# Two-layer modulated mixer and feed-forward network with residual layer norms

A Trainium2 kernel in raw Bass for eight cores, and a series of changes to it. Each change is traced through the code, then its result is given.

The kernel works through phases M and F of two layers, with tiles of 512 tokens held feature-major in SBUF. Weights pass through a six-slot ring, `WR`: Pool DMAs cast them from fp32, or SP DMAs load bf16 copies that `cast_one` or `w_get` wrote to `wb_d` earlier. PE accumulates in PSUM banks 0 to 5 through `nextbank`, while banks 6 and 7 hold layer-norm sums; ACT, DVE and Pool do the elementwise work, and the norm of one tile is queued in `later` and stepped through during the next. Many buffers share arena bytes, and `Region` objects with per-engine and per-DMA semaphore counts order each write against earlier accesses of the same bytes, and each read against earlier writes.

## The inputs

The reference program's inputs, by name, type and shape, before any split over the cores:

~~~text
x: float32 [16, 2048, 2048]
c: float32 [16, 2048]
w_mod: float32 [2, 2048, 12288]
b_mod: float32 [2, 12288]
w_in: float32 [2, 2048, 3584]
w_pool: float32 [2, 4, 128, 128]
ls_pool: float32 [2, 512]
conv_w: float32 [2, 31, 768]
conv_b: float32 [2, 768]
ln_conv_g: float32 [2, 768]
ln_conv_b: float32 [2, 768]
w_sgu: float32 [2, 6, 128, 128]
b_sgu: float32 [2, 6, 128]
ln_sgu_g: float32 [2, 768]
ln_sgu_b: float32 [2, 768]
w_out: float32 [2, 2048, 2048]
ln_mix_g: float32 [2, 2048]
ln_mix_b: float32 [2, 2048]
w_ff1: float32 [2, 2048, 8192]
w_ff2: float32 [2, 8192, 2048]
ln_ff_g: float32 [2, 2048]
ln_ff_b: float32 [2, 2048]
~~~

## The kernel

This version passes the check below. Parts that the changes do not touch are left out, as marked.

~~~python
import numpy as np
import concourse.bass as bass
import concourse.mybir as mybir
from concourse.bass_utils import run_bass_kernel_spmd
from contextlib import ExitStack
F32 = mybir.dt.float32
BF16 = mybir.dt.bfloat16
U8 = mybir.dt.uint8
I32 = mybir.dt.int32
F32R = mybir.dt.float32r
AF = mybir.ActivationFunctionType
ALU = mybir.AluOpType
D = 2048
KC = 16
T = 512
L_ALL = 2
SEQ = 2048
NSLOT = 44
SLOTE = 8192
ALPHA = (2.0 * L_ALL) ** 0.25
EPS = 1e-5
EPSM = EPS / (ALPHA * ALPHA)
NCORES = 8
NGC = 192
NTILE = 8
NR = 6
PHASES = [("M", 0), ("F", 0), ("M", 1), ("F", 1)]
class Sem:
    def __init__(self, h):
        self.h = h
        self.count = 0
class Region:
    _all = {}
    def __init__(self, space, lo, hi, name=""):
        self.space, self.lo, self.hi, self.name = space, lo, hi, name
        self.w = None
        self.r = {}
        self._ov = None
        self._ver = -1
        Region._all.setdefault(space, []).append(self)
    def overlaps(self):
        lst = Region._all[self.space]
        if self._ver != len(lst):
            self._ov = [o for o in lst if o.lo < self.hi and self.lo < o.hi]
            self._ver = len(lst)
        return self._ov
class Eng:
    def __init__(self, h, sem, is_pe=False):
        self.h, self.sem, self.is_pe = h, sem, is_pe
        self.known = {}
class K:
    def __init__(self, nc, es):
        self.nc, self.es = nc, es
        self.eng = {}
        for name, h in (("pe", nc.tensor), ("act", nc.scalar), ("dve", nc.vector),
                        ("pool", nc.gpsimd), ("sp", nc.sync)):
            self.eng[name] = Eng(h, self.newsem("e_" + name), is_pe=(name == "pe"))
    def newsem(self, name):
        return Sem(self.es.enter_context(self.nc.semaphore(name)))
    def _waits(self, E, reads, writes):
        deps = {}
        def add(tk):
            s, v = tk
            if deps.get(s, 0) < v:
                deps[s] = v
# ... lines 66 to 82 left out
    def op(self, eng, fn, reads=(), writes=(), inc=True):
        E = self.eng[eng]
        self._waits(E, reads, writes)
        ins = fn()
        v = E.sem.count + 1
        if inc:
            ins.then_inc(E.sem.h, 1)
            E.sem.count += 1
        for R in reads:
            if R.r.get(E.sem, 0) < v:
                R.r[E.sem] = v
        for R in writes:
            R.w = (E.sem, v)
            R.r = {}
        return ins
    def dma(self, q, out, in_, reads, writes, sem, **kw):
        E = self.eng[q]
        self._waits(E, reads, writes)
        ins = E.h.dma_start(out=out, in_=in_, **kw)
        ins.then_inc(sem.h, 16)
        sem.count += 16
        for R in reads:
            R.r[sem] = sem.count
        for R in writes:
            R.w = (sem, sem.count)
            R.r = {}
        return ins
    def dmas(self, q, pairs, reads, writes, sem):
        E = self.eng[q]
        self._waits(E, reads, writes)
        for out, in_ in pairs:
            E.h.dma_start(out=out, in_=in_).then_inc(sem.h, 16)
            sem.count += 16
        for R in reads:
            R.r[sem] = sem.count
        for R in writes:
            R.w = (sem, sem.count)
            R.r = {}
class Buf:
    def __init__(self, arena_ap, lo, nbytes, name):
        self.a, self.lo, self.nbytes, self.name = arena_ap, lo, nbytes, name
        self.reg = Region("sb", lo, lo + nbytes, name)
        self._subs = {}
    def v(self, dt, lo=0, n=None):
        esz = 4 if dt in (F32, I32, F32R) else (2 if dt == BF16 else 1)
        if n is None:
            n = (self.nbytes - lo) // esz
        return self.a[:, self.lo + lo:self.lo + lo + n * esz].bitcast(dt)
    def sub(self, lo, nbytes):
        key = (lo, nbytes)
        if key not in self._subs:
            self._subs[key] = Region("sb", self.lo + lo, self.lo + lo + nbytes, f"{self.name}[{lo}]")
        return self._subs[key]
NMS = 12
SLOT_COLS = [8192, 8192, 8192, 6144, 6144, 8192, 8192, 4096] + [8192] * 36
MOD_AFTER = {"M": [2, 5, 0, 6], "F": [18, 25]}
def _mod_plan():
    plan = {("M", 0, 0): [9, 10, 8, 11]}
    for t in range(6):
        plan[("M", 0, 1 + t)] = [12 + 2 * t, 13 + 2 * t]
    for t in range(6):
        plan[("F", 0, 2 + t)] = [24 + 2 * t, 25 + 2 * t]
        plan[("M", 1, t)] = [36 + 2 * t, 37 + 2 * t]
    return plan
def _cast_plan():
    plan, keep = {}, {}
    f0 = [NMS + s for s in range(32)]
    pre = f0[3::8]
    for i, g in enumerate(pre):
        plan[("M", 0, 2 + i)] = [g]
    for i, g in enumerate(g for g in f0 if g not in pre):
        keep[g] = (0, 1, 1, 2, 2, 3, 3)[i % 7]
    l1 = [NSLOT + s for s in range(NMS)]
    f1 = [NSLOT + NMS + s for s in range(32)]
    for i, g in enumerate(g for j, g in enumerate(f1) if j % 2):
        keep[g] = i % 4
    l1 += f1[0::2]
    for ti, n in ((3, 2), (4, 6), (5, 7), (6, 7), (7, 6)):
        plan[("F", 0, ti)], l1 = l1[:n], l1[n:]
    assert not l1
    for g in range(NMS):
        keep[g] = 0
    return plan, keep
def build_program():
    nc = bass.Bass("TRN2", target_bir_lowering=False)
    ntok = NTILE * T
    def dram(name, shape, dt, kind):
        return nc.dram_tensor(name, shape, dt, kind=kind).ap()
    x_d = dram("x", [ntok, D], F32, "ExternalInput")
    y_d = dram("y", [ntok, D], F32, "ExternalOutput")
    wsl_d = dram("wsl", [L_ALL * NSLOT * 128, SLOTE], F32, "ExternalInput")
    wmod_d = dram("wmod", [NGC // 4 * 128, 8192], F32, "ExternalInput")
    bmod_d = dram("bmod", [128, NGC], F32, "ExternalInput")
    c2_d = dram("c2", [128, 32], F32, "ExternalInput")
    NPP = L_ALL * (24 * 8 + 6 * 3 + 4 + 16 * 4 + 12)
# ... lines 178 to 180 left out
    wst_d = dram("wst", [128, L_ALL * 6 * 128], F32, "ExternalInput")
    wb_d = dram("wb", [L_ALL * NSLOT * 128, SLOTE], BF16, "Internal")
    HW = 32 + SEQ
    hb_d = dram("hb", [L_ALL * 2 * 6 * 128, HW], BF16, "Internal")
    xs_d = [None] + [dram(f"xs{i}", [NTILE * 128, KC * T], F32, "Internal") for i in range(1, 4)]
    Region._all = {}
    es = ExitStack()
    with es:
        k = K(nc, es)
        ARENA = 212800
        arena_t = es.enter_context(nc.sbuf_tensor("arena", [128, ARENA], U8))
        arena = arena_t[:, :]
        psum_t = es.enter_context(nc.psum_tensor("ps", [128, 8 * 512], F32))
        psum = psum_t[:, :]
        banks = [psum[:, i * 512:(i + 1) * 512] for i in range(8)]
        bank_r = [Region("ps", i * 2048, (i + 1) * 2048, f"bank{i}") for i in range(8)]
        rr = [0]
        def nextbank():
            i = rr[0] % 6
            rr[0] += 1
            return banks[i], bank_r[i]
        SUMB, SQB = 6, 7
        cur = [0]
        def alloc(name, nbytes):
            lo = (cur[0] + 63) // 64 * 64
            cur[0] = lo + nbytes
            assert cur[0] <= ARENA, (name, cur[0])
            return Buf(arena, lo, nbytes, name)
        HT = alloc("hT", 16384)
        PRE = alloc("pre", 32768)
        U0 = (cur[0] + 63) // 64 * 64
        cur[0] = U0 + 65536
        WR = [alloc(f"wr{i}", 8192) for i in range(NR)]
        uo = [U0]
        def ualloc(name, nbytes):
            lo = (uo[0] + 63) // 64 * 64
            uo[0] = lo + nbytes
            assert uo[0] <= U0 + 65536, (name, uo[0] - U0)
            return Buf(arena, lo, nbytes, name)
        YT = ualloc("yT", 16384)
        AT = ualloc("aT", 2 * 528 * 4)
        PT = ualloc("ptmp", 2 * 528 * 4)
        NR4 = 6
        VLN = Buf(arena, AT.lo, 4 * 768 * 2, "vln")
        assert PT.lo + PT.nbytes - AT.lo >= 4 * 768 * 2
        VG = Buf(arena, PRE.lo + 6 * 2048, 4 * 768 * 4, "vg")
        XT = [ualloc(f"xt{i}", 2048) for i in range(7)]
        XB = ualloc("xb", 4 * 2048)
        HC = Buf(arena, XB.lo, 3 * 1024, "hcT")
        CW = ualloc("cw", 24 * 8 * 32 * 2)
        WMT = ualloc("wmt", 6 * 128 * 2)
        WPB = ualloc("wpb", 4 * 128 * 2)
        B2 = ualloc("b2", 6 * 128 * 4)
        WST32 = Buf(arena, XB.lo, 3072, "wst32")
        BSR = Buf(arena, XB.lo + 3072, 3072, "bsr")
        WP32 = Buf(arena, XB.lo + 6144, 2048, "wp32")
        H1 = Buf(arena, U0, 65536, "h1T")
        WMB = [Buf(arena, PRE.lo, 16384, "wmb0"), Buf(arena, PRE.lo + 16384, 16384, "wmb1"), HT]
        XN = WR[0:4]
        XI = alloc("xi", 4 * 2048)
        R4 = [Buf(arena, XI.lo, 4352, "r4_0"), Buf(arena, XB.lo + 3072, 4352, "r4_1")]
        R4 += [Buf(arena, PRE.lo + i * 4352, 4352, f"r4_{i + 2}") for i in range(NR4 - 2)]
        XR = alloc("xr", 4 * 2048)
        XO = alloc("xo", 2 * 2048)
        ACC = alloc("acc", 2 * 2048)
        ONE32 = alloc("one32", 512)
        TMPA = alloc("tmpa", 2048)
        FT = alloc("ft", 2 * 2048)
# ... lines 249 to 251 left out
        ONEB = alloc("oneb", 256)
        PP = alloc("pp", NPP * 4)
        MOD2 = alloc("mod2", NGC * 2 * 4)
        DER = alloc("der", 4 * L_ALL * 32 * 4)
        INVC = alloc("invc", 4 * 16 * 4)
        AHALO = alloc("ahalo", 4 * 16 * 4)
        SMALL = alloc("small", 512)
        EPSB = alloc("eps", 16)
        BMD = alloc("bmd", NGC * 4)
        CSTAT = alloc("cstat", KC * 32 * 2)
        C2 = Buf(arena, FT.lo, 128, "c2")
        ONESF = ONE32
        IOTA = Buf(arena, FT.lo + 1024, 64, "iota")
        IOTF = Buf(arena, FT.lo + 1088, 64, "iotf")
# ... lines 266 to 273 left out
        assert o == NPP
        def ppv(nm, l, i0=0, n=1):
            o, per = ppo[nm]
            a = o + l * per + i0
            return PP.v(F32)[:, a:a + n]
# ... lines 279 to 330 left out
        cw = CW.v(BF16).rearrange("p (g m) -> p g m", m=32)
        def prr(kc):
            return PRE.sub(kc * 2048, 2048)
        def hr(kc):
            return HT.sub(kc * 1024, 1024)
        def yr(kc):
            return YT.sub(kc * 1024, 1024)
        def h1r(j):
            return H1.sub(j * 1024, 1024)
        def hcr(c):
            return HC.sub(c % 3 * 1024, 1024)
        def atr(s):
            return AT.sub(s * 2112, 2112)
        def xir(s):
            return XI.sub(s * 2048, 2048)
        def xrr(s):
            return XR.sub(s * 2048, 2048)
        def xor_(s):
            return XO.sub(s * 2048, 2048)
        def vgr(s):
            return VG.sub(s * 3072, 3072)
        def smr(s):
            return SMALL.sub(s * 128, 128)
        def ftr(s):
            return FT.sub(s * 2048, 2048)
        for buf, src in ((C2, c2_d), (BMD, bmod_d), (PP, pp_d)):
# ... lines 357 to 361 left out
        def mod_all(l, m):
            gc = l * 96 + m * 16
            return mod2[:, gc * 2:(gc + 16) * 2].rearrange("p (k b) -> p k b", b=2)
        def modr(l, m):
            return MOD2.sub((l * 96 + m * 16) * 8, 128)
        def dr(idx, l):
            return DER.sub((idx * L_ALL + l) * 128, 128)
        def dv(idx, l):
            a = (idx * L_ALL + l) * 32
            return der[:, a:a + 32].rearrange("p (k b) -> p k b", b=2)
        def dsc(idx, l, kc, b):
            a = (idx * L_ALL + l) * 32 + kc * 2 + b
            return der[:, a:a + 1]
        def shv(l, m, kc, b):
            a = (l * 96 + m * 16 + kc) * 2 + b
            return mod2[:, a:a + 1]
# ... lines 378 to 390 left out
        def mod_fold():
            if not modq:
                return
            grp = modq.pop(0)
            bank, bankr = nextbank()
            for c4 in range(4):
                k.op("pe", lambda c4=c4, bank=bank: nc.tensor.matmul(
                    bank[:, c4 * 2:c4 * 2 + 2], lhsT=modt[:, c4 * 128:(c4 + 1) * 128], rhs=selb,
                    start=True, stop=True), [MODT, I4.reg], [bankr], inc=(c4 == 3))
            gc = grp * 4
            k.op("dve", lambda bank=bank, gc=gc: nc.vector.tensor_tensor(
                out=mod2[:, gc * 2:gc * 2 + 8].rearrange("p (c b) -> p c b", b=2),
                in0=bank[:, 0:8].rearrange("p (c b) -> p c b", b=2),
                in1=BMD.v(F32)[:, gc:gc + 4].unsqueeze(2).to_broadcast([128, 4, 2]), op=ALU.add),
                [bankr, BMD.reg], [MOD2.sub(gc * 8, 32)])
            l, m, q = grp // 24, (grp % 24) // 4, grp % 4
            if q == 3 and m in (1, 4):
                idx = S1M if m == 1 else S1F
                k.op("dve", lambda: nc.vector.tensor_scalar(out=dv(idx, l), in0=mod_all(l, m), scalar1=1.0,
                                                           scalar2=None, op0=ALU.add), [modr(l, m)], [dr(idx, l)])
            if q == 3 and m in (2, 5):
                idx = GMA if m == 2 else GFA
                k.op("dve", lambda: nc.vector.tensor_scalar(out=dv(idx, l), in0=mod_all(l, m), scalar1=1.0 / ALPHA,
                                                           scalar2=None, op0=ALU.mult), [modr(l, m)], [dr(idx, l)])
        stream = []
        for it in items:
            ph, l, ti = it
            mods = dict(zip(MOD_AFTER[ph], mod_plan.get(it, [])))
            for s in (0, 1, 2, 5, 3, 4, 6, 7, 8, 9, 10, 11) if ph == "M" else range(12, 44):
                stream += [("w", l, s, h, ti) for h in range(1 if s == 7 else 2)]
                if s in mods:
                    stream += [("mod", mods[s], h) for h in range(2)]
        st = {"issued": 0, "taken": 0}
        def half(s, h):
            n = SLOT_COLS[s] // (1 if s == 7 else 2)
            return slice(h * n, (h + 1) * n), n
        def w_issue():
            i = st["issued"]
            key = stream[i]
            rb_ = WR[i % NR]
            if key[0] == "mod":
                _, g, h = key
                k.dma("pool", rb_.v(BF16), wmod_d[g * 128:(g + 1) * 128, h * 4096:(h + 1) * 4096], [], [rb_.reg],
                      ringsem_sw[i % NR], max_dma_last_dim=8192)
            else:
                _, l, s, h, ti = key
                g = l * NSLOT + s
                cols, n = half(s, h)
                rows = slice(g * 128, (g + 1) * 128)
                if ti <= keep_at.get(g, -1):
                    k.dma("pool", rb_.v(BF16)[:, 0:n], wsl_d[rows, cols], [], [rb_.reg], ringsem_sw[i % NR],
                          max_dma_last_dim=8192)
                else:
                    assert R_slot[g, h].w is not None
                    k.dma("sp", rb_.v(BF16)[:, 0:n], wb_d[rows, cols], [R_slot[g, h]], [rb_.reg], ringsem[i % NR])
            st["issued"] += 1
        def w_get(*key, hold=0):
            i = st["taken"]
            assert stream[i][:len(key)] == key, (stream[i], key)
            while st["issued"] <= min(i + NR - 1 - hold, len(stream) - 1):
                w_issue()
            st["taken"] += 1
            if key[0] == "w":
                _, l, s, h, ti = stream[i]
                g = l * NSLOT + s
                if keep_at.get(g, -1) == ti:
                    cols, n = half(s, h)
                    k.dma("sp", wb_d[g * 128:(g + 1) * 128, cols], WR[i % NR].v(BF16)[:, 0:n], [WR[i % NR].reg],
                          [R_slot[g, h]], stsem[i % NR])
            return WR[i % NR]
        def mod_here(it, s):
            mods = dict(zip(MOD_AFTER[it[0]], mod_plan.get(it, [])))
            if s in mods:
                mod_fold()
                a = w_get("mod", mods[s], 0)
                mod_group(mods[s], a, w_get("mod", mods[s], 1, hold=1))
        casts = {"n": 0, "queue": [], "credit": 0.0, "rate": 0.0}
        def cast_tile(it, ticks):
            while casts["queue"]:
                cast_one()
            casts["queue"] = [(g, h) for g in cast_plan.get(it, []) for h in range(1 if g % NSLOT == 7 else 2)]
            casts["credit"], casts["rate"] = 0.0, len(casts["queue"]) / (0.75 * ticks)
        def cast_one():
            g, h = casts["queue"].pop(0)
            s = castsem[casts["n"] % 8]
            casts["n"] += 1
            cols, n = half(g % NSLOT, h)
            rows = slice(g * 128, (g + 1) * 128)
            E = k.eng["pool"]
            if E.known.get(s, 0) < s.count:
                E.h.wait_ge(s.h, s.count)
                E.known[s] = s.count
            k.dma("pool", wb_d[rows, cols], wsl_d[rows, cols], [], [R_slot[g, h]], s, max_dma_last_dim=8192)
        later = []
        def step(n=1):
            for _ in range(n):
                if later:
                    later.pop(0)()
        def tick(n=1):
            casts["credit"] = min(casts["credit"] + casts["rate"] * n, 2.0)
            if any(key[0] == "mod" for key in stream[st["taken"]:st["issued"] + 2]):
                return
            if casts["queue"] and casts["credit"] >= 1.0:
                casts["credit"] -= 1.0
                cast_one()
        def ln_stats(nfeat, eps_col, extra=None):
            inv = 1.0 / nfeat
            k.op("act", lambda: nc.scalar.activation(out=tmpa, in_=banks[SUMB], func=AF.Square, scale=inv),
                 [bank_r[SUMB]], [TMPA.reg])
            if extra:
                extra()
            k.op("dve", lambda: nc.vector.scalar_tensor_tensor(out=tmpa, in0=banks[SQB], scalar=inv, in1=tmpa,
                                                              op0=ALU.mult, op1=ALU.subtract),
                 [bank_r[SQB], TMPA.reg], [TMPA.reg])
            k.op("act", lambda: nc.scalar.activation(out=tmpa, in_=tmpa, func=AF.Sqrt,
                                                    bias=epsb[:, eps_col:eps_col + 1], scale=1.0),
                 [TMPA.reg, EPSB.reg], [TMPA.reg])
            k.op("dve", lambda: nc.vector.reciprocal(out=banks[SQB], in_=tmpa), [TMPA.reg], [bank_r[SQB]])
        xocnt = [0]
        def main_ln(it):
            ph, l, ti = it
            gname, bname = ("lnmg", "lnmb") if ph == "M" else ("lnfg", "lnfb")
            pi = PHASES.index((ph, l))
            lastp = pi == len(PHASES) - 1
            last = it == items[-1]
            def centre():
                k.op("act", lambda: nc.scalar.activation(out=ft[:, 0, :], in_=banks[SUMB], func=AF.Copy, scale=1.0 / D),
                     [bank_r[SUMB], TMPA.reg], [ftr(0)])
            def norm(kc):
                if last and kc % 2:
                    k.op("pool", lambda: nc.gpsimd.tensor_tensor(
                        out=pre[:, kc, :], in0=pre[:, kc, :], in1=ft[:, 0, :], op=ALU.subtract),
                        [prr(kc), ftr(0)], [prr(kc)])
                else:
                    k.op("dve", lambda: nc.vector.scalar_tensor_tensor(
                        out=pre[:, kc, :], in0=banks[SUMB], scalar=-1.0 / D, in1=pre[:, kc, :],
                        op0=ALU.mult, op1=ALU.add), [prr(kc), bank_r[SUMB]], [prr(kc)])
                k.op("dve", lambda: nc.vector.tensor_tensor(out=pre[:, kc, :], in0=banks[SQB], in1=pre[:, kc, :],
                                                           op=ALU.mult), [prr(kc), bank_r[SQB]], [prr(kc)])
                k.op("act", lambda: nc.scalar.activation(
                    out=pre[:, kc, :], in_=pre[:, kc, :], func=AF.Identity,
                    scale=ppv(gname, l, kc), bias=ppv(bname, l, kc)), [prr(kc), PP.reg], [prr(kc)])
            def store(q):
                k.dma("act", xs_d[pi + 1][ti * 128:(ti + 1) * 128, q * 2048:(q + 1) * 2048],
                      PRE.v(F32)[:, q * 2048:(q + 1) * 2048], [prr(q * 4 + j) for j in range(4)],
                      [R_xs[pi + 1, ti, q * 4 + j] for j in range(4)], presem[q])
            def put(kc):
                bank, bankr = nextbank()
                for tb in range(4):
                    k.op("pe", lambda tb=tb: nc.tensor.transpose(
                        bank[:, tb * 128:(tb + 1) * 128], pre[:, kc, tb * 128:(tb + 1) * 128], id32),
                        [prr(kc), ID32.reg], [bankr], inc=(tb == 3))
                s = xocnt[0] % 2
                xocnt[0] += 1
                k.op("act", lambda: nc.scalar.activation(out=xo[:, s, :], in_=bank, func=AF.Copy), [bankr], [xor_(s)])
                k.dma("sp", y_d[ti * T:(ti + 1) * T, kc * 128:(kc + 1) * 128].rearrange("(b p) f -> p b f", p=128),
                      xo[:, s, :].rearrange("p (b f) -> p b f", f=128), [xor_(s)], [R_y[ti, kc]], xosem[s])
            def one(kc):
                norm(kc)
                if lastp and kc >= 2:
                    put(kc - 2)
                if not lastp and kc % 4 == 1 and kc > 1:
                    store(kc // 4 - 1)
            out = [lambda: ln_stats(float(D), 1, centre if last else None)]
            out += [lambda kc=kc: one(kc) for kc in range(KC)]
            if lastp:
                out += [lambda: put(KC - 2), lambda: put(KC - 1)]
            else:
                out += [lambda: store(3)]
            return out
        def resid_evac(it, gidx, oc, bank, bankr):
            ph, l, ti = it
            b = ti * T // SEQ
            s = oc % 4
            res, resr = (XT[oc].v(F32), XT[oc].reg) if it[:2] == PHASES[0] else (xr_[:, s, :], xrr(s))
            k.op("dve", lambda: nc.vector.scalar_tensor_tensor(
                out=pre[:, oc, :], in0=bank, scalar=dsc(gidx, l, oc, b), in1=res,
                op0=ALU.mult, op1=ALU.add), [bankr, resr, dr(gidx, l)], [prr(oc)])
            sqd, sqr = (acc[:, 1, :], accr[1]) if oc == 0 else (ft[:, oc % 2, :], ftr(oc % 2))
            k.op("act", lambda: nc.scalar.activation(out=sqd, in_=pre[:, oc, :], func=AF.Square), [prr(oc)], [sqr])
            if oc == 1:
                k.op("pool", lambda: nc.gpsimd.tensor_tensor(out=acc[:, 0, :], in0=pre[:, 0, :], in1=pre[:, 1, :],
                                                            op=ALU.add), [prr(0), prr(1)], [accr[0]])
            if oc > 1:
                k.op("pool", lambda: nc.gpsimd.tensor_tensor(out=acc[:, 0, :], in0=acc[:, 0, :], in1=pre[:, oc, :],
                                                            op=ALU.add), [accr[0], prr(oc)], [accr[0]])
            if oc > 0:
                k.op("pool", lambda: nc.gpsimd.tensor_tensor(out=acc[:, 1, :], in0=acc[:, 1, :], in1=sqd,
                                                            op=ALU.add), [accr[1], sqr], [accr[1]])
        hl = XI.v(BF16)[:, 0:2048].rearrange("p (i j t) -> p i j t", j=2, t=T)
        hlr = [XI.sub(i * 2048, 2048) for i in range(2)]
        def parts():
            for i in range(2):
                k.op("act", lambda i=i: nc.scalar.activation(out=hl[:, i, 0, :], in_=acc[:, i, :], func=AF.Copy),
                     [accr[i]], [hlr[i]])
                k.op("pool", lambda i=i: nc.gpsimd.tensor_tensor(out=hl[:, i, 1, :], in0=acc[:, i, :],
                                                                in1=hl[:, i, 0, :], op=ALU.subtract),
                     [accr[i], hlr[i]], [hlr[i]])
        def stats():
            for i, bn in enumerate((SUMB, SQB)):
                for j in range(2):
                    k.op("pe", lambda i=i, j=j, bn=bn: nc.tensor.matmul(
                        banks[bn], lhsT=oneb, rhs=hl[:, i, j, :], start=(j == 0), stop=(j == 1)),
                        [ONEB.reg, hlr[i]], [bank_r[bn]], inc=(j == 1))
        def resid_load(it, oc):
            ph, l, ti = it
            pi = PHASES.index((ph, l))
            if pi == 0:
                return
            s = oc % 4
            k.dma("sp", xr_[:, s, :], xs_d[pi][ti * 128:(ti + 1) * 128, oc * T:(oc + 1) * T],
                  [R_xs[pi, ti, oc]], [xrr(s)], xrsem[s])
# ... lines 603 to 616 left out
        def h_first(it):
            ahead = 8 if it[:2] == PHASES[0] else 4
            for kc in range(ahead):
                h_load(it, kc)
        def h_next(it, kc):
            if it[:2] != PHASES[0]:
                ahead = kc + 4
            else:
                ahead = kc + 5 if kc % 4 == 3 else KC
            if ahead < KC:
                h_load(it, ahead)
        def h_turns(it, oc):
            if not it:
                return ()
            if it[:2] == PHASES[0]:
                return (oc,)
            return range(0 if oc == 0 else oc + 2, min(oc + 3, KC))
        def turn(kc):
            buf = (XI, XB)[kc // 4 % 2]
            bank, bankr = nextbank()
            for tb in range(4):
                c0 = tb * 512 + kc % 4 * 128
                k.op("pe", lambda tb=tb, c0=c0: nc.tensor.transpose(
                    bank[:, tb * 128:(tb + 1) * 128], buf.v(F32)[:, c0:c0 + 128], id32),
                    [buf.reg, ID32.reg], [bankr], inc=(tb == 3))
            return bank, bankr
# ... lines 643 to 681 left out
        def mixer_consts(l):
# ... lines 683 to 694 left out
            bsr = BSR.v(F32).rearrange("p (a t) -> p a t", t=128)
            def sums():
                for h0, n in ((0, 4), (4, 2)):
                    bank, bankr = nextbank()
                    k.op("pe", lambda: nc.tensor.matmul(
                        bank[:, 0:n * 128], lhsT=oneb, rhs=WMT.v(BF16)[:, h0 * 128:(h0 + n) * 128], start=True,
                        stop=True), [ONEB.reg, WMT.reg], [bankr])
                    for h in range(h0, h0 + n):
                        k.op("dve", lambda h=h: nc.vector.scalar_tensor_tensor(
                            out=b2[:, h, :], in0=bank[:, (h - h0) * 128:(h - h0 + 1) * 128], scalar=ppv("sgb", l, h),
                            in1=bsr[:, h, :], op0=ALU.mult, op1=ALU.add), [bankr, BSR.reg, PP.reg], [B2.reg])
            return sums
        sums0 = mixer_consts(0)
        def start_mod(grp):
            mod_group(grp, WMB[grp % 3])
            mod_fold()
            if grp + 3 < 8:
                g = grp + 3
                k.dma("pool", WMB[g % 3].v(BF16), wmod_d[g * 128:(g + 1) * 128, :], [], [WMB[g % 3].reg],
                      wmsem[g % 3], max_dma_last_dim=8192)
# ... lines 715 to 727 left out
        for kc in range(KC):
# ... lines 729 to 732 left out
            else:
                k.op("dve", lambda kc=kc: nc.vector.tensor_scalar(
                    out=hT[:, kc, :], in0=XT[kc].v(F32), scalar1=dsc(S1M, 0, kc, 0), scalar2=shv(0, 0, kc, 0),
                    op0=ALU.mult, op1=ALU.add), [XT[kc].reg, dr(S1M, 0), modr(0, 0)], [hr(kc)])
        def mm16(bank, bankr, wbuf, c, src, srcr, order=None):
            wv = wbuf.v(BF16)
            order = order or range(KC)
            for ki, kc in enumerate(order):
                e0 = (c % 2 * 16 + kc) * 128
                k.op("pe", lambda ki=ki, kc=kc, e0=e0: nc.tensor.matmul(
                    bank, lhsT=wv[:, e0:e0 + 128], rhs=src[:, kc, :], start=(ki == 0), stop=(ki == KC - 1)),
                    [wbuf.reg, srcr(kc)], [bankr], inc=(ki == KC - 1))
        def mm32(bank, bankr, wbuf, h, src, srcr):
            wv = wbuf.v(BF16)
            for j in range(32):
                kc = h * 32 + j
                k.op("pe", lambda j=j, kc=kc: nc.tensor.matmul(
                    bank, lhsT=wv[:, j * 128:(j + 1) * 128], rhs=src[:, kc, :], start=(kc == 0), stop=(kc == 63)),
                    [wbuf.reg, srcr(kc)], [bankr], inc=(j == 31))
        def mixer(it, nxt):
# ... lines 753 to 755 left out
            cast_tile(it, 50)
            sums = (sums0 if l == 0 else mixer_consts(l)) if ti == 0 else None
            def keep(c):
                r0, t0 = ((l * 2 + b) * 6 + c) * 128, 32 + (ti * T) % SEQ
                k.dma("sp", hb_d[r0:r0 + 128, t0:t0 + T], hcT[:, c % 3, :], [hcr(c)], [R_hb[l, ti, c]], hbsem[c % 3])
            def spread(c):
                assert len(later) <= (19, 19, 11, 7, 7, 3)[c]
                r0, t0 = ((l * 2 + b) * 6 + c) * 128, 32 + (ti * T) % SEQ
                rows = hb_d[r0:r0 + 128, :].rearrange("(g p) t -> p g t", p=32)
                reg = R4[c].reg
                if seq_start:
                    k.op("pool", lambda: nc.gpsimd.memset(r4[c][:, :, 4:36], 0.0), [], [reg])
                    k.dmas("sp", [(r4[c][32 * sh:32 * sh + 32, :, 32 + sh:544], rows[:, :, t0:t0 + T - sh])
                                  for sh in range(4)], [R_hb[l, ti, c]], [reg], r4sem[c])
                else:
                    k.dmas("sp", [(r4[c][32 * sh:32 * sh + 32, :, 4:544], rows[:, :, t0 - 28 - sh:t0 + T - sh])
                                  for sh in range(4)], [R_hb[l, ti - 1, c], R_hb[l, ti, c]], [reg], r4sem[c])
            SPREAD_AT = {3: 0, 5: 1, 8: 2, 10: 3, 11: 4}
            for ci in range(12):
                if ci % 2 == 0:
                    wbuf = w_get("w", l, ci // 4, ci // 2 % 2)
                c = ci // 2
                bank, bankr = nextbank()
                mm16(bank, bankr, wbuf, ci, hT, hr)
                fr = ftr(c % 2)
                if ci % 2 == 0:
                    k.op("act", lambda: nc.scalar.activation(out=ft[:, c % 2, :], in_=bank, func=AF.Sigmoid),
                         [bankr], [fr])
                else:
                    k.op("dve", lambda: nc.vector.tensor_tensor(
                        out=hcT[:, c % 3, :], in0=bank, in1=ft[:, c % 2, :], op=ALU.mult), [bankr, fr], [hcr(c)])
                step((1, 0)[ci] if ci < 2 else 2)
                tick()
                if ci % 2 == 1:
                    keep(c)
                if ci == 4 and sums:
                    sums()
                if ci in SPREAD_AT:
                    spread(SPREAD_AT[ci])
                if ci % 4 == 1:
                    mod_fold()
                if ci % 4 == 3:
                    mod_here(it, ci // 4)
            while later:
                step()
            def pool_scan(g):
                s = g % 2
                w = 2 << g
                src, srcr = aT[:, s, :], atr(s)
                c = 1
                i = 0
                while c < w:
                    dst, dstr = ptmp[:, i % 2, :], PT.sub((i % 2) * 2112, 2112)
                    k.op("dve", lambda src=src, dst=dst, c=c: nc.vector.tensor_tensor(
                        out=dst[:, 2 * c - 1:528], in0=src[:, 2 * c - 1:528], in1=src[:, c - 1:528 - c],
                        op=ALU.add), [srcr], [dstr])
                    src, srcr = dst, dstr
                    c *= 2
                    i += 1
                k.op("dve", lambda: nc.vector.scalar_tensor_tensor(
                    out=yT[:, g, :], in0=src[:, 16:528], scalar=1.0 / w, in1=aT[:, s, 16:528],
                    op0=ALU.mult, op1=ALU.subtract), [srcr, atr(s)], [yr(g)])
                if seq_start:
                    k.op("dve", lambda: nc.vector.tensor_tensor(
                        out=small[:, 96:112], in0=src[:, 16:32], in1=INVC.v(F32)[:, g * 16:(g + 1) * 16],
                        op=ALU.mult), [srcr, INVC.reg], [smr(3)])
                    k.op("dve", lambda: nc.vector.tensor_tensor(
                        out=yT[:, g, 0:16], in0=small[:, 96:112], in1=aT[:, s, 16:32], op=ALU.subtract),
                        [smr(3), atr(s)], [yr(g)])
                k.op("pool", lambda: nc.gpsimd.tensor_copy(out=ahalo[:, g], in_=aT[:, s, 512:528]),
                     [atr(s)], [AHALO.sub(g * 64, 64)])
            def pool_map(g):
                bank, bankr = nextbank()
                k.op("pe", lambda: nc.tensor.matmul(bank, lhsT=wpb[:, g, :], rhs=yT[:, g, :], start=True, stop=True),
                     [WPB.reg, yr(g)], [bankr])
                k.op("act", lambda: nc.scalar.activation(
                    out=yT[:, g, :], in_=bank, func=AF.Identity, scale=ppv("ls", l, g), bias=0.0),
                    [bankr, PP.reg], [yr(g)])
            def sgu(h):
# ... lines 835 to 841 left out
                k.op("dve", lambda: nc.vector.scalar_tensor_tensor(
                    out=ft[:, s, :].rearrange("p (b t) -> p b t", t=128),
                    in0=bank.rearrange("p (b t) -> p b t", t=128), scalar=ppv("sgg", l, h),
                    in1=b2[:, h, :].unsqueeze(1).to_broadcast([128, 4, 128]),
                    op0=ALU.mult, op1=ALU.add), [bankr, B2.reg, PP.reg], [ftr(s)])
                k.op("dve", lambda: nc.vector.tensor_tensor(
                    out=yT[:, 10 + h, :], in0=ft[:, s, :], in1=yT[:, 10 + h, :], op=ALU.mult),
                    [ftr(s), yr(10 + h)], [yr(10 + h)])
            for g in range(4):
                if g % 2 == 0:
                    wbuf = w_get("w", l, 5, g // 2)
                s = g % 2
                if seq_start:
                    k.op("pool", lambda: nc.gpsimd.memset(aT[:, s, 0:16], 0.0), [], [atr(s)])
                else:
                    k.op("pool", lambda: nc.gpsimd.tensor_copy(out=aT[:, s, 0:16], in_=ahalo[:, g]),
                         [AHALO.sub(g * 64, 64)], [atr(s)])
                bank, bankr = nextbank()
                mm16(bank, bankr, wbuf, g, hT, hr)
                k.op("act", lambda: nc.scalar.activation(out=aT[:, s, 16:528], in_=bank, func=AF.Copy),
                     [bankr], [atr(s)])
                if g == 0:
                    mod_fold()
                if g == 1:
                    spread(5)
                pool_scan(g)
                tick()
            for c in range(6):
                bank, bankr = nextbank()
                for m in range(8):
                    for g in range(4):
                        k.op("pe", lambda m=m, g=g: nc.tensor.matmul(
                            bank[32 * g:32 * g + 32, :], lhsT=cw[:, (4 * c + g) * 8 + m, :],
                            rhs=r4[c][:, g, 32 - 4 * m:544 - 4 * m], start=(m == 0), stop=(m == 7)),
                            [CW.reg, R4[c].reg], [bankr], inc=(m == 7 and g == 3))
                sqd, sqr = (acc[:, 1, :], accr[1]) if c == 0 else (ft[:, c % 2, :], ftr(c % 2))
                k.op("act", lambda: nc.scalar.activation(
                    out=yT[:, 4 + c, :], in_=bank, func=AF.Identity, bias=ppv("convb", l, c), scale=1.0),
                    [bankr, PP.reg], [yr(4 + c)])
                k.op("act", lambda: nc.scalar.activation(
                    out=sqd, in_=bank, func=AF.Square, bias=ppv("convb", l, c), scale=1.0),
                    [bankr, PP.reg], [sqr])
                if c == 0:
                    k.op("dve", lambda: nc.vector.tensor_copy(out=tmpa, in_=yT[:, 4, :]), [yr(4)], [TMPA.reg])
                else:
                    k.op("dve", lambda: nc.vector.tensor_tensor(out=tmpa, in0=tmpa, in1=yT[:, 4 + c, :], op=ALU.add),
                         [TMPA.reg, yr(4 + c)], [TMPA.reg])
                if c > 0:
                    k.op("pool", lambda: nc.gpsimd.tensor_tensor(out=acc[:, 1, :], in0=acc[:, 1, :], in1=sqd,
                                                                op=ALU.add), [accr[1], sqr], [accr[1]])
                tick(2)
            mod_here(it, 5)
            mod_fold()
            def conv_norm(c):
                k.op("dve", lambda: nc.vector.scalar_tensor_tensor(
                    out=pre[:, c, :], in0=banks[SUMB], scalar=-1.0 / 768.0, in1=yT[:, 4 + c, :],
                    op0=ALU.mult, op1=ALU.add), [yr(4 + c), bank_r[SUMB]], [prr(c)])
                k.op("dve", lambda: nc.vector.tensor_tensor(out=pre[:, c, :], in0=banks[SQB],
                                                           in1=pre[:, c, :], op=ALU.mult),
                     [prr(c), bank_r[SQB]], [prr(c)])
            def conv_act(c):
                k.op("act", lambda: nc.scalar.activation(
                    out=yT[:, 4 + c, :], in_=pre[:, c, :], func=AF.Silu,
                    scale=ppv("lncg", l, c), bias=ppv("lncb", l, c)), [prr(c), PP.reg], [yr(4 + c)])
            def cstats():
                for bn, src, srcr in ((SUMB, tmpa, TMPA.reg), (SQB, acc[:, 1, :], accr[1])):
                    k.op("pe", lambda: nc.tensor.matmul(banks[bn], lhsT=ONE32.v(F32), rhs=src, start=True, stop=True),
                         [ONE32.reg, srcr], [bank_r[bn]])
            cnorm = [cstats, lambda: ln_stats(768.0, 0)] + [lambda c=c: conv_norm(c) for c in range(6)]
            wz = [w_get("w", l, 3 + i // 2, i % 2, hold=i) for i in range(4)]
            SMR = [SMALL.sub(0, 384)]
            for tb in range(4):
                for half in range(2):
                    bank, bankr = nextbank()
                    for kc in range(KC):
                        wbuf = wz[half * 2 + kc // 8]
                        wv = wbuf.v(BF16)[:, kc % 8 * 384:(kc % 8 + 1) * 384]
                        k.op("pe", lambda kc=kc, wv=wv, bank=bank, tb=tb: nc.tensor.matmul(
# ... lines 920 to 1031 left out
def _chunk_a(W, col):
    return W[:, col:col + 128].reshape(16, 128, 128).transpose(1, 0, 2).reshape(128, 2048)
def _slots_for_layer(w_in, w_out, w_ff1, w_ff2):
    sl = np.zeros((NSLOT, 128, SLOTE), np.float32)
    def put(s0, W, cols):
        for ci, col in enumerate(cols):
            sl[s0 + ci // 4][:, (ci % 4) * 2048:(ci % 4 + 1) * 2048] = _chunk_a(W, col)
# ... lines 1039 to 1061 left out
    def pch(a, n):
        return f(a).reshape(L_ALL, n, 128).transpose(2, 0, 1)
# ... lines 1064 to 1075 left out
def _main_maps(sh, xs, batches):
    maps = []
    for r in range(len(xs)):
        c2 = np.ascontiguousarray(sh["cT"].reshape(128, 16, 16)[:, :, list(batches[r])].reshape(128, 32))
        maps.append({"x": xs[r], "wsl": sh["slots"], "wmod": sh["wmod"], "bmod": sh["bmod"], "c2": c2,
                     "pp": sh["pp"], "bsr": sh["bsr"], "wp": sh["wp"], "wst": sh["wst"]})
    return maps
def kernel(**inputs):
    x = np.asarray(inputs["x"], dtype=np.float32)
    B, S_, D_ = x.shape
    sh = _prep_shared(inputs)
    xs = [np.ascontiguousarray(x[2 * r:2 * r + 2].reshape(2 * S_, D_)) for r in range(NCORES)]
    nc = build_program()
    res = run_bass_kernel_spmd(nc, _main_maps(sh, xs, [(2 * r, 2 * r + 1) for r in range(NCORES)]),
                               core_ids=list(range(NCORES)))
    out = np.stack([np.asarray(res.results[r]["y"], dtype=np.float32).reshape(2, S_, D_) for r in range(NCORES)])
    return out.reshape(B, S_, D_)
~~~

## The check

Each version is built for the chip and then run in the instruction-level simulator with its race detector on. The run must end, and the outputs must be finite and agree with the reference within bounds. A version can fail by a data race (a PSUM bank conflict among them), a semaphore race, a deadlock, NaN or inf, wrong values, a read of memory that it has not written, or a refusal by the build. The simulator fills memory that was never written with NaN and refuses most reads of bytes that still belong to an earlier tile.

## Change 1, to the kernel above

~~~diff
--- before.py
+++ after.py
@@ -487,18 +487,14 @@
                 if later:
                     later.pop(0)()
         def tick(n=1):
-            casts["credit"] = min(casts["credit"] + casts["rate"] * n, 2.0)
-            if any(key[0] == "mod" for key in stream[st["taken"]:st["issued"] + 2]):
-                return
-            if casts["queue"] and casts["credit"] >= 1.0:
+            casts["credit"] += casts["rate"] * n
+            while casts["queue"] and casts["credit"] >= 1.0:
                 casts["credit"] -= 1.0
                 cast_one()
-        def ln_stats(nfeat, eps_col, extra=None):
+        def ln_stats(nfeat, eps_col):
             inv = 1.0 / nfeat
             k.op("act", lambda: nc.scalar.activation(out=tmpa, in_=banks[SUMB], func=AF.Square, scale=inv),
                  [bank_r[SUMB]], [TMPA.reg])
-            if extra:
-                extra()
             k.op("dve", lambda: nc.vector.scalar_tensor_tensor(out=tmpa, in0=banks[SQB], scalar=inv, in1=tmpa,
                                                               op0=ALU.mult, op1=ALU.subtract),
                  [bank_r[SQB], TMPA.reg], [TMPA.reg])
@@ -512,19 +508,10 @@
             gname, bname = ("lnmg", "lnmb") if ph == "M" else ("lnfg", "lnfb")
             pi = PHASES.index((ph, l))
             lastp = pi == len(PHASES) - 1
-            last = it == items[-1]
-            def centre():
-                k.op("act", lambda: nc.scalar.activation(out=ft[:, 0, :], in_=banks[SUMB], func=AF.Copy, scale=1.0 / D),
-                     [bank_r[SUMB], TMPA.reg], [ftr(0)])
             def norm(kc):
-                if last and kc % 2:
-                    k.op("pool", lambda: nc.gpsimd.tensor_tensor(
-                        out=pre[:, kc, :], in0=pre[:, kc, :], in1=ft[:, 0, :], op=ALU.subtract),
-                        [prr(kc), ftr(0)], [prr(kc)])
-                else:
-                    k.op("dve", lambda: nc.vector.scalar_tensor_tensor(
-                        out=pre[:, kc, :], in0=banks[SUMB], scalar=-1.0 / D, in1=pre[:, kc, :],
-                        op0=ALU.mult, op1=ALU.add), [prr(kc), bank_r[SUMB]], [prr(kc)])
+                k.op("dve", lambda: nc.vector.scalar_tensor_tensor(
+                    out=pre[:, kc, :], in0=banks[SUMB], scalar=-1.0 / D, in1=pre[:, kc, :],
+                    op0=ALU.mult, op1=ALU.add), [prr(kc), bank_r[SUMB]], [prr(kc)])
                 k.op("dve", lambda: nc.vector.tensor_tensor(out=pre[:, kc, :], in0=banks[SQB], in1=pre[:, kc, :],
                                                            op=ALU.mult), [prr(kc), bank_r[SQB]], [prr(kc)])
                 k.op("act", lambda: nc.scalar.activation(
@@ -551,7 +538,7 @@
                     put(kc - 2)
                 if not lastp and kc % 4 == 1 and kc > 1:
                     store(kc // 4 - 1)
-            out = [lambda: ln_stats(float(D), 1, centre if last else None)]
+            out = [lambda: ln_stats(float(D), 1)]
             out += [lambda kc=kc: one(kc) for kc in range(KC)]
             if lastp:
                 out += [lambda: put(KC - 2), lambda: put(KC - 1)]
~~~

The change lets `tick` issue as many casts as its uncapped credit allows, drops its early return for "mod" entries, and sends every `norm` subtraction of the last tile through DVE, removing `centre`. Two things are to be checked: whether each `castsem` has at most one cast outstanding when a tick issues several, and whether `banks[SUMB]` keeps its sums until the last `norm(kc)` has read it.

`cast_one` takes `castsem[casts["n"] % 8]`, so a semaphore comes round after eight casts. Before each DMA, `if E.known.get(s, 0) < s.count:` leads to `E.h.wait_ge(s.h, s.count)` on Pool, where `s.count` is the full total, 16 per cast. The wait sits in `cast_one`, not in `tick`, so several casts in one tick only bring it forward. A cast reads the input `wsl_d` and needs no later Pool instruction to finish. One cast per semaphore holds, and uncapped credit issues no cast later than before.

`nextbank` uses `rr[0] % 6`, so rotating work stays in banks 0 to 5. Bank 6 is written by `stats` and `cstats`; `items[-1]` has no following tile to run either, and `norm` names `bank_r[SUMB]` as read for every `kc`. ACT's `Square` of `banks[SUMB]` writes `tmpa`, which DVE reads before any `norm`, so the two engines' reads are ordered. Each `norm` subtraction has one PSUM input and forms `pre` minus sum over `D`, the value that `centre` supplied being that quotient.

Verdict: it passes the check.

Result: the version passed the check.

## Change 2, to the kernel above

~~~diff
--- before.py
+++ after.py
@@ -866,6 +866,7 @@
                     spread(5)
                 pool_scan(g)
                 tick()
+            k.op("dve", lambda: nc.vector.memset(tmpa, 0.0), [], [TMPA.reg])
             for c in range(6):
                 bank, bankr = nextbank()
                 for m in range(8):
@@ -881,11 +882,9 @@
                 k.op("act", lambda: nc.scalar.activation(
                     out=sqd, in_=bank, func=AF.Square, bias=ppv("convb", l, c), scale=1.0),
                     [bankr, PP.reg], [sqr])
-                if c == 0:
-                    k.op("dve", lambda: nc.vector.tensor_copy(out=tmpa, in_=yT[:, 4, :]), [yr(4)], [TMPA.reg])
-                else:
-                    k.op("dve", lambda: nc.vector.tensor_tensor(out=tmpa, in0=tmpa, in1=yT[:, 4 + c, :], op=ALU.add),
-                         [TMPA.reg, yr(4 + c)], [TMPA.reg])
+                k.op("dve", lambda: nc.vector.scalar_tensor_tensor(
+                    out=tmpa, in0=bank, scalar=ppv("convb", l, c), in1=tmpa, op0=ALU.add,
+                    op1=ALU.add), [bankr, PP.reg, TMPA.reg], [TMPA.reg])
                 if c > 0:
                     k.op("pool", lambda: nc.gpsimd.tensor_tensor(out=acc[:, 1, :], in0=acc[:, 1, :], in1=sqd,
                                                                 op=ALU.add), [accr[1], sqr], [accr[1]])
~~~

The change zeroes `tmpa` before the convolution loop and accumulates into it from `bank` plus the `convb` bias on DVE, instead of from `yT`. Two things are to be checked: whether the memset of `tmpa` comes after every earlier use and before the first accumulation, and whether the DVE read of `bank` is kept apart from the ACT reads of the same bank.

The memset stands after the `g` loop; by the end of `while later:` the previous tile's `ln_stats`, the earlier user of `tmpa`, has been issued. It names `TMPA.reg` as written, the accumulations name it as read and written, and all of them run on DVE. The zero is in place before `c == 0`.

In that iteration the last matmul leaves a PE count in `bankr.w`. ACT then reads `bank` twice, for `AF.Identity` and `AF.Square`. `op` files a read in `R.r` and leaves `R.w` alone. The DVE instruction names `[bankr, PP.reg, TMPA.reg]`, whose writers are PE, the parameter load and the DVE memset; `yr(4)`, the region ACT writes, is gone. `centre` shows that two reads do not order each other: it lists `TMPA.reg` though its activation reads only `banks[SUMB]`, to hold DVE's write behind it.

DVE's last tie to ACT is the `aT` copy that `pool_scan(3)` read. The `Square` and the DVE read can therefore share one bank on all 128 partitions. The Trainium skill's PSUM page counts ScalarE and VectorE reads of one bank and quadrant as a collision that corrupts data.

Verdict: it fails with a data race.

Result: the version failed with a data race.

~~~text
PsumBankConflict: PSUM bank conflict (core 0): DVE READ(ps) and the earlier Activation READ(ps) both use PSUM bank 0, partitions 0-31, and nothing orders them: the earlier instruction is Activation instruction #31 and engine DVE is only synchronized with Activation instructions through #29. Two engines may not access one 2048-byte PSUM bank within the same 32-partition quadrant at the same time, reads included and whether or not their bytes overlap (here partitions 0-127 on Activation and 0-127 on DVE): the bank is one single-ported RAM per partition and the hardware does not arbitrate. On trn2 the NEFF runs to completion and NRT reports TRAINIUM_NC_ERROR_TYPE_PSUM_COLLISION (NRT_EXEC_COMPLETED_WITH_ERR, code 1004), a colliding read can return corrupted data and a colliding Activation or DVE write is mostly dropped; measured for every pairing of a PE write, an Activation read or write and a DVE read or write in one block, clean across quadrants and across banks. Order the two with a semaphore wait, or put them on different banks. (neuron-cc's scheduler fences such pairs, in a pass concourse does not run; Tile serializes the accesses to each PSUM bank.)
[cut]
~~~

## Change 3, to the kernel above

~~~diff
--- before.py
+++ after.py
@@ -881,11 +881,9 @@
                 k.op("act", lambda: nc.scalar.activation(
                     out=sqd, in_=bank, func=AF.Square, bias=ppv("convb", l, c), scale=1.0),
                     [bankr, PP.reg], [sqr])
-                if c == 0:
-                    k.op("dve", lambda: nc.vector.tensor_copy(out=tmpa, in_=yT[:, 4, :]), [yr(4)], [TMPA.reg])
-                else:
-                    k.op("dve", lambda: nc.vector.tensor_tensor(out=tmpa, in0=tmpa, in1=yT[:, 4 + c, :], op=ALU.add),
-                         [TMPA.reg, yr(4 + c)], [TMPA.reg])
+                k.op("dve", lambda: nc.vector.scalar_tensor_tensor(
+                    out=tmpa, in0=bank, scalar=ppv("convb", l, c), in1=tmpa, op0=ALU.add,
+                    op1=ALU.add), [bankr, PP.reg, TMPA.reg], [TMPA.reg])
                 if c > 0:
                     k.op("pool", lambda: nc.gpsimd.tensor_tensor(out=acc[:, 1, :], in0=acc[:, 1, :], in1=sqd,
                                                                 op=ALU.add), [accr[1], sqr], [accr[1]])
~~~

The change drops the separate `c == 0` copy and, for every `c`, adds `bank` plus the `convb` bias to `tmpa` on DVE, instead of summing `yT`. Two things are to be checked: whether the DVE read of `bank` is kept apart from the ACT reads of the same bank, and whether `tmpa` holds only the current tile's six terms when `cstats` reads it.

At `c == 0` ACT reads `bank` for `AF.Identity` and `AF.Square`, and DVE then reads it too. The DVE instruction names `[bankr, PP.reg, TMPA.reg]`: `bankr.w` is a PE count, and `yr(4)`, which tied DVE to ACT, is no longer named. The bank reads are left unordered, which is one fault.

`TMPA` is a 2048-byte buffer of its own. The removed `tensor_copy` at `c == 0` filled it without reading it; the new instruction takes `in1=tmpa` for every `c`. The other writer is `ln_stats`. In the first mixer tile `ln_stats` is reached through `cnorm`, listed after this loop, and through `main_ln`, which follows that tile's `resid_evac`. So the first DVE accumulation fetches 512 columns that nothing has filled.

Both faults lie in one instruction. The unwritten operand fails by DVE's own fetch under any timing of ACT, while on a chip the collision needs an overlapping partner. A chip would add leftover bytes there, and in later tiles the `Sqrt` result that the previous `ln_stats` left in `tmpa`, so `cstats` would sum a stale seventh term.

Verdict: it reads memory that it has not written, or goes out of bounds.

Result: the version read memory that it had not written, or went out of bounds.

~~~text
RuntimeError: Attempt to read data for sbuf tensor arena (id: 6) accessed memory that's uninitialized
~~~
